# A change to a kernel

A Trainium2 kernel in raw Bass. Each change is traced through the code before it is run; then its result is given, and at the end why.

## The inputs

From the reference program:

~~~python
D_MODEL = 1024
BATCH = 1
SEQ = 512
DEPTH = 2
HEAD_DIM = 64
N_HEADS_A = 8
N_HEADS_B = 8
N_KV_HEADS_B = 2
DILATED_BRANCHES = ((128, 1), (512, 4), (2048, 16))
WINDOW_B = 128
REL_BUCKETS = 32
REL_MAX_DIST = 1024
N_REL_HEADS = N_HEADS_A + N_HEADS_B
D_ATTN_IN = (3 * N_HEADS_A + N_HEADS_B + 2 * N_KV_HEADS_B) * HEAD_DIM
D_ATTN_OUT = (N_HEADS_A + N_HEADS_B) * HEAD_DIM
RWKV_HEAD = 64
RWKV_HEADS = D_MODEL // RWKV_HEAD
DECAY_LORA = 64
AAA_LORA = 64
GATE_LORA = 128
D_FF = 4 * D_MODEL
N_ATTN_LAYERS = (DEPTH + 1) // 2
N_RWKV_LAYERS = DEPTH // 2
NORM_EPS = 1e-6
GN_EPS = 64e-5
NEG_INF = -1e30
F32 = jnp.float32
DEPTH_2 = 1
PLE_DIM = 256
S5_WIDTH = 512
S5_GROUP = 16
S5_GROUPS = S5_WIDTH // S5_GROUP
S5_STATE = 64
S5_DT_MIN = 1e-3
S5_DT_MAX = 1e-1
LRU_WIDTH = 1280
LRU_HEADS = 10
LRU_HEAD_DIM = LRU_WIDTH // LRU_HEADS
LRU_C = 8.0
CONV_WIDTH = 4
IN_COLS = 2 * S5_WIDTH + 2 * LRU_WIDTH + 2 * D_MODEL
_drawn_inputs = setup_inputs
def setup_inputs(seed=0):
    out = dict(first_inputs(seed))
    for name, value in second_inputs(seed + 1).items():
        if name != "x":
            out[name + "_2"] = value
    return out
def setup_inputs(seed=0):
    import zlib
    import numpy as np
    out = dict(_drawn_inputs(seed))
    spreads = {}
    factors = {'attn_sink': 8.0,
     'rk_gn_b': 4.613,
     'rk_w1': 5.709,
     'rk_w2': 6.013,
     's5_a_re_2': 64.0,
     's5_a_im_2': 37.576,
     's5_log_dt_2': 45.056,
     's5_b_re_2': 52.864,
     's5_b_im_2': 54.632,
     's5_c_re_2': 52.768,
     's5_c_im_2': 51.952,
     'conv_b_2': 5.697,
     'lru_b_a_2': 44.761,
     'lru_b_x_2': 8.0,
     'g_post_2': 2.849}
    for name, (base, spread) in spreads.items():
        noise = np.random.default_rng([zlib.crc32(name.encode()), seed]).standard_normal(out[name].shape)
        drawn = base * np.exp(spread * noise) if base else spread * noise
        out[name] = __import__('jax').numpy.asarray(drawn.astype(out[name].dtype))
    for name, factor in factors.items():
        out[name] = (out[name] * factor).astype(out[name].dtype)
    return out
~~~

## The kernel

This version passes the check below. Parts that the changes do not touch are left out, as marked.

~~~python
from contextlib import ExitStack
import numpy as np
import concourse.bass as bass
from concourse import mybir
P = 128
SEQ = 512
D = 1024
DT = D // P
FF = 4 * D
FT = FF // P
HEAD = 64
NORM_EPS = 1e-6
GN_EPS = 64e-5
NEG = -1e30
ARENA = 30800
UPB = 8
RING = 4
AHEAD = 2
BLOCK = UPB * P
CH = 64
# ... lines 21 to 24 left out
XT = S5W // P
LRUW = 1280
LT = LRUW // P
# ... lines 28 to 36 left out
PAD = SEQ + 2
# ... lines 38 to 43 left out
DENSE = [
    ("qk", 13, DT), ("v", 5, DT), ("attn_out", DT, DT),
    ("up0a", FT // 2, DT), ("down0a", DT, FT // 2), ("up0b", FT // 2, DT), ("down0b", DT, FT // 2),
    ("lora_w", 1, DT), ("lora_a", 1, DT), ("lora_g", 2, DT),
    ("r", DT, DT), ("k", DT, DT), ("rv", DT, DT), ("o", DT, DT),
    ("up1a", FT // 2, DT), ("down1a", DT, FT // 2), ("up1b", FT // 2, DT), ("down1b", DT, FT // 2),
# ... lines 50 to 56 stand in the diff
    for name, n, k in DENSE:
        first_block[name], first_tile[name] = len(last_tile), tile
        units = n * k
        for b in range(-(-units // UPB)):
            last = min(units, (b + 1) * UPB) - 1
            last_tile.append(tile + last // k + 1)
            split += name in SPLIT
# ... lines 64 to 66 left out
FIRST_BLOCK, FIRST_TILE, LAST_TILE, SPLIT_COUNT = plan()
# ... lines 68 to 87 left out
def constants():
# ... lines 89 to 101 left out
    def level(rows_first, l):
        w = 1 << l
        same = (row // (2 * w)) == (col // (2 * w))
        low, high = (row, col) if rows_first else (col, row)
# ... lines 106 to 128 left out
def program(nc, t, out, stop=None):
    ctx = ExitStack()
    with ctx:
        def sb(name, width):
            return ctx.enter_context(nc.sbuf_tensor(name, [P, width], F32))
        sems = {}
        def sem(name):
            if name not in sems:
                sems[name] = ctx.enter_context(nc.semaphore(name))
            return sems[name]
        def rounded(name, buf, width, first=0):
            return nc.alloc_sbuf_tensor_at(name, [P, width], F32R, offset=nc.lookup_mloc(buf).addr + 4 * first)
        ring = sb("ring", RING * BLOCK)
        ring_lo = rounded("ring_lo", ring, RING * BLOCK)
        ring_hi = ctx.enter_context(nc.sbuf_tensor("ring_hi", [P, RING * BLOCK], F32R))
        h = sb("h", DT * SEQ)
        u = sb("u", DT * PAD)
        u_lo = rounded("u_lo", u, DT * PAD)
# ... lines 147 to 153 left out
        arena = sb("arena", ARENA)
        ps = ctx.enter_context(nc.psum_tensor("ps", [P, 8 * SEQ], F32))
        lines_dram = nc.dram_tensor("bias_lines", [16, 2 * SEQ], F32)
        top = [0]
# ... lines 158 to 162 left out
        def take_rounded(name, width):
            take(width)
            return rounded(name, arena, width, top[0] - width)
        def take_parts(name, width):
            value, low = take(width), rounded(name + "_lo", arena, width, top[0] - width)
            return value, low, take_rounded(name + "_hi", width)
        def bank(b, width=SEQ):
            return ps[:, b * SEQ:b * SEQ + width]
        def tile(buf, i):
            return buf[:, bass.ts(i, SEQ)]
        def u_tile(i, shift=0):
            return u[:, bass.ds(i * PAD + 1 + shift, SEQ)]
        def u_lo_tile(i):
            return u_lo[:, bass.ds(i * PAD + 1, SEQ)]
# ... lines 177 to 180 left out
        def square_tile(n, x):
            return u_tile(x) if n % 2 else sq[:, x % 2 * SEQ:(x % 2 + 1) * SEQ]
# ... lines 183 to 189 left out
        def derived(at, n=1):
            return der[:, at:at + n]
        wbuf = take(DT * SEQ)
        stage0 = top[0]
# ... lines 194 to 196 left out
        attnT = take(DT * SEQ)
# ... lines 198 to 202 left out
        pt_sb = [take(SEQ) for _ in range(2)]
        o_tok = [take(P) for _ in range(2)]
# ... lines 205 to 216 stand in the diff
        kk = take(DT * SEQ)
        kTr = take(DT * SEQ)
# ... lines 219 to 222 left out
        pair0 = top[0]
        mixb = [take(DT * SEQ) for _ in range(2)]
        top[0] = pair0
        spare = [u[:, n * SEQ:(n + 1) * SEQ] for n in range(DT)]
        spare += [take(SEQ) for _ in range((ARENA - top[0]) // SEQ - 2)]
        names = ["al", "ro", "ka", "be", "kd", "g", "L", "Ma", "Mb", "Mr", "T", "TT", "X", "LM"]
        R = [dict(zip(names, spare[len(names) * d:])) for d in range(2)]
        vt, v_st = sq[:, 0:SEQ], sq[:, SEQ:2 * SEQ]
        st_w = [take(CH) for _ in range(2)]
        st_u = [take(CH) for _ in range(2)]
        st_s = [[take(CH) for _ in range(2)] for _ in range(2)]
# ... lines 234 to 239 stand in the diff
        gs = take(DT * SEQ)
        gl = take(DT * SEQ)
        lrux = take(LT * LPAD)
        free0 = [take(SEQ) for _ in range((ARENA - top[0]) // SEQ)]
        sgt = free0[0:2]
        s5b = u[:, 0:2 * ST * P]
        free1 = [tile(wbuf, n) for n in range(DT)] + free0
        V = [dict(zip(["A", "B", "S", "C", "v1", "v2", "v3", "v4"], free1[8 * n:])) for n in range(2)]
        conv = [u[:, n * SEQ:(n + 1) * SEQ] for n in range(DT)] + [tile(s5x, n) for n in range(2)]
        rate = [tile(wbuf, n) for n in range(DT)] + [tile(s5x, n) for n in range(2, 4)]
        i_t, root, fa, fb = free0[0:2], free0[2:4], free0[4:6], free0[6:8]
        pT = s5g[:, 0:2 * SEQ]
        def tmp(n):
            return arena[:, tmp0 + n * ST:tmp0 + (n + 1) * ST]
        y_ready, y_taken = sem("y_ready"), sem("y_taken")
        landed = [sem(f"weights_landed_{s}") for s in range(RING)]
        block = ctx.enter_context(nc.Block())
        @block.sync
        def _(sp):
            def stream(first, end):
                b = first
                while b < end:
                    step, m = None, 1
                    while b >= RING and b + RING * (m + 1) <= end:
                        now = [LAST_TILE[b + RING * m + j - RING] for j in range(RING)]
                        was = [LAST_TILE[b + RING * (m - 1) + j - RING] for j in range(RING)]
# ... lines 266 to 269 left out
                    if m >= 2:
                        with sp.Fori(0, m) as i:
                            for j in range(RING):
                                sp.wait_ge(y_ready, i * step + LAST_TILE[b + j - RING])
                                slot = (b + j) % RING
                                sp.dma_start(ring[:, slot * BLOCK:(slot + 1) * BLOCK],
                                             t["wall"][bass.ds(i * RING + b + j, 1)].rearrange("a p n -> (a p) n")
                                             ).then_inc(landed[slot], 16)
                        b += RING * m
                    else:
                        if b >= RING:
                            sp.wait_ge(y_ready, LAST_TILE[b - RING])
                        slot = b % RING
                        sp.dma_start(ring[:, slot * BLOCK:(slot + 1) * BLOCK], t["wall"][b]).then_inc(landed[slot], 16)
# ... lines 284 to 322 left out
        def _(pe):
            def dense(name, rhs, steps=1, rhs_ready=None, first=0, count=None):
                n, k = SHAPE[name]
                per = n // steps
                b0, t0 = FIRST_BLOCK[name], FIRST_TILE[name]
                def step(i):
                    for j in range(per):
                        if t0 + j >= 2:
                            pe.wait_ge(y_taken, i * per + (t0 + j - 1))
                        for x in range(k):
                            unit = j * k + x
                            b = b0 + unit // UPB
                            if unit % UPB == 0 or x == 0:
                                if name in SPLIT:
                                    pe.wait_ge(sem("weights_split"), i * (per * k // UPB) + SPLIT_COUNT[b])
                                else:
                                    rounds = per * k // UPB // RING if steps > 1 else 0
                                    pe.wait_ge(landed[b % RING], i * (16 * rounds) + 16 * (b // RING + 1))
                            if rhs_ready is not None:
                                rhs_ready(j, x)
                            at = (b % RING) * BLOCK + unit % UPB * P
                            if name in SPLIT:
                                high, low = rhs(x)
                                y, w_hi, w_lo = bank((t0 + j) % 2), ring_hi[:, at:at + P], ring_lo[:, at:at + P]
                                nc.tensor.matmul(y, w_hi, high, start=x == 0, stop=False)
                                nc.tensor.matmul(y, w_hi, low, start=False, stop=False)
                                mm = nc.tensor.matmul(y, w_lo, high, start=False, stop=x == k - 1)
                                continue
                            mm = nc.tensor.matmul(bank((t0 + j) % 2), ring[:, at:at + P], rhs(x),
                                                  start=x == 0, stop=x == k - 1)
                        mm.then_inc(y_ready, 1)
                if steps == 1:
                    step(0)
                else:
                    assert per % 2 == 0 and per * k % (UPB * RING) == 0
                    with pe.Fori(0, steps) as i:
                        step(i)
            def mean_square(n):
                for x in range(DT):
                    pe.wait_ge(sem("sq_ready"), DT * n + x + 1)
                    if x == 0 and n:
# ... lines 364 to 371 stand in the diff
                mm = nc.tensor.matmul(bank(5 + half)[0:16, :], rel_sb, onehot[:, half * SEQ:(half + 1) * SEQ],
                                      start=True, stop=True)
# ... lines 374 to 392 stand in the diff
                def place(n):
# ... lines 394 to 413 left out
                def values(n):
# ... lines 415 to 418 left out
                    for x in range(4):
                        at = x * 640 + e * HEAD
                        v = vtok[:, bass.ds(i * P + at, HEAD)] if half == 0 else vtok[:, at + 512:at + 512 + HEAD]
                        mm = nc.tensor.matmul(bank(6 + n % 2, HEAD),
                                              pt_sb[n % 2][:, x * P:(x + 1) * P], v, start=x == 0, stop=x == 3)
                    mm.then_inc(sem("o_ready"), 1)
                def turn_out(m):
                    pe.wait_ge(sem("o_taken"), i * 16 + (2 * m + 2))
                    if m >= 2:
                        pe.wait_ge(sem("ot_taken"), i * 8 + m)
                    nc.tensor.transpose(bank(m % 2, P), o_tok[m % 2], const("ident")
                                        ).then_inc(sem("ot_ready"), 1)
                pe.wait_ge(sem("ot_taken"), i * 8 + 1)
# ... lines 432 to 440 left out
                        turn_out((n - 3) // 2)
# ... lines 442 to 456 stand in the diff
            mlp(0, 2)
# ... lines 458 to 460 left out
            for m, (name, waits) in enumerate([("lora_w", 1), ("lora_a", 1), ("lora_g", 1), ("r", 1), ("k", 1), ("rv", 1)]):
                dense(name, lambda x: tile(mixb[m % 2], x),
# ... lines 463 to 472 left out
            def each(out, lhsT, rhs):
                pe.nop(nofuse=True)
                for c in range(NCH):
                    for e in range(2):
                        rows, at = slice(e * HEAD, (e + 1) * HEAD), slice(c * CH, (c + 1) * CH)
                        mm = nc.tensor.matmul(out[rows, at], lhsT[rows, at], rhs[rows, at], start=True, stop=True)
                return mm
            def each_turned(out, a):
                pe.nop(nofuse=True)
                for c in range(NCH):
                    for e in range(2):
                        rows, at = slice(e * HEAD, (e + 1) * HEAD), slice(c * CH, (c + 1) * CH)
                        mm = nc.tensor.matmul(out[rows, at], a[rows, at], const("eye", 0, CH)[rows, :],
                                              start=True, stop=True)
                return mm
            with pe.Fori(0, DT) as i:
# ... lines 489 to 493 left out
                A, B, C, O = [[bank(4 * d + x) for d in range(2)] for x in range(4)]
# ... lines 495 to 520 left out
                for l in range(1, LEVELS):
# ... lines 522 to 527 left out
                    for d in range(2):
                        n = 2 * (l - 1) + d
                        pe.wait_ge(sem("x_taken"), i * 10 + (n + 1))
                        mm = each(B[d], R[d]["TT"], R[d]["X"])
                        if l < LEVELS - 1:
                            mm = each(C[d], R[d]["X"], R[d]["TT"])
                        mm.then_inc(sem("dt_ready"), 1)
                for j in range(NCH):
                    for d in range(2):
                        n = 2 * j + d
                        c = j if d == 0 else NCH - 1 - j
                        at = slice(c * CH, (c + 1) * CH)
# ... lines 540 to 544 left out
                        for e in range(2):
                            rows = slice(e * HEAD, (e + 1) * HEAD)
                            mm = nc.tensor.matmul(A[d][rows, 0:CH], R[d]["Ma"][rows, at], vt[rows, at],
                                                  start=True, stop=j == 0)
                            if j:
                                mm = nc.tensor.matmul(A[d][rows, 0:CH], R[d]["al"][rows, at], st_s[d][j % 2][rows, :],
                                                      start=False, stop=True)
                        mm.then_inc(sem("w_ready"), 1)
                    for d in range(2):
                        n = 2 * j + d
                        c = j if d == 0 else NCH - 1 - j
                        at = slice(c * CH, (c + 1) * CH)
                        pe.wait_ge(sem("w_taken"), i * 16 + (n + 1))
                        pe.nop(nofuse=True)
                        for e in range(2):
                            rows = slice(e * HEAD, (e + 1) * HEAD)
                            mm = nc.tensor.matmul(B[d][rows, 0:CH], R[d]["T"][rows, at], st_w[d][rows, :],
                                                  start=True, stop=True)
                        mm.then_inc(sem("u_ready"), 1)
                    for d in range(2):
                        n = 2 * j + d
                        c = j if d == 0 else NCH - 1 - j
                        at = slice(c * CH, (c + 1) * CH)
                        pe.wait_ge(sem("u_taken"), i * 16 + (n + 1))
                        pe.nop(nofuse=True)
                        if j < NCH - 1:
                            for e in range(2):
# ... lines 572 to 574 left out
                                mm = nc.tensor.matmul(C[d][rows, 0:CH], R[d]["ka"][rows, at], vt[rows, at],
                                                      start=False, stop=True)
                            mm.then_inc(sem("s_ready_rw"), 1)
                        for e in range(2):
                            rows = slice(e * HEAD, (e + 1) * HEAD)
                            nc.tensor.matmul(O[d][rows, at], st_u[d][rows, :], R[d]["Mb"][rows, at],
                                             start=True, stop=False)
                            mm = nc.tensor.matmul(O[d][rows, at], vt[rows, at], R[d]["Mr"][rows, at],
                                                  start=False, stop=j == 0)
                            if j:
                                mm = nc.tensor.matmul(O[d][rows, at], st_s[d][j % 2][rows, :], R[d]["ro"][rows, at],
                                                      start=False, stop=True)
                        mm.then_inc(sem("o_ready_rw"), 1)
# ... lines 588 to 599 left out
            dense("o", lambda x: tile(rT, x))
            mean_square(5)
            if stop == "rwkv":
                return
            mlp(1, 6)
# ... lines 605 to 614 stand in the diff
                pe.wait_ge(sem("s5_turned"), 2 * (j + 1))
                m, rows = j // 4, slice(j % 4 * 32, j % 4 * 32 + 32)
# ... lines 617 to 631 left out
            dense("glu", lambda x: tile(s5x, x),
                  rhs_ready=lambda j, x: pe.wait_ge(sem("gelu_ready"), x + 1) if j == 0 else None)
            dense("w_bs", lambda x: tile(s5g, x),
                  rhs_ready=lambda j, x: pe.wait_ge(sem("s5_gated"), x + 1) if j == 0 else None)
            t0, b0 = FIRST_TILE["lru"], FIRST_BLOCK["lru"]
            for n in range(2 * LT):
                pe.wait_ge(y_taken, t0 + n - 1)
                if n % UPB == 0:
                    b = b0 + n // UPB
                    pe.wait_ge(landed[b % RING], 16 * (b // RING + 1))
                at = ((b0 + n // UPB) % RING) * BLOCK + n % UPB * P
                pe.wait_ge(sem("conv_ready"), n // 2 + 1)
                nc.tensor.matmul(bank((t0 + n) % 2), ring[:, at:at + P], conv[n // 2], start=True, stop=True
                                 ).then_inc(y_ready, 1)
            dense("w_bl", lambda x: tile(lrug, x),
                  rhs_ready=lambda j, x: pe.wait_ge(sem("lru_gated"), x + 1) if j == 0 else None)
            dense("w_out", lambda x: tile(gs, x),
# ... lines 649 to 651 left out
            dense("ple", lambda x: pT[:, x * SEQ:(x + 1) * SEQ])
            dense("gate", lambda x: tile(h, x),
                  rhs_ready=lambda j, x: pe.wait_ge(sem("h_ready"), 4 * DT + x + 1) if j == 0 else None)
        @block.scalar
        def _(act):
# ... lines 657 to 659 left out
                nc.scalar.activation(square_tile(n, x), src, ACT.Square).then_inc(sem("sq_ready"), 1)
            def split_high(b, i=0, step=0):
# ... lines 662 to 667 stand in the diff
                    act.wait_ge(sem("normed"), DT * n)
                nc.scalar.activation(rstd[:, :], bank(7), ACT.Sqrt, bias=const("eps", 0, 1)).then_inc(sem("rms_ready"), 1)
            def pre_norm(n):
                for x in range(DT):
                    if n == 0:
                        act.wait_ge(sem("x_loaded"), 16)
                    else:
# ... lines 675 to 682 stand in the diff
                root_mean(n)
            def take_tile(name, x, dst, func=ACT.Copy, **kw):
                act.wait_ge(y_ready, FIRST_TILE[name] + x + 1)
                nc.scalar.activation(dst, bank((FIRST_TILE[name] + x) % 2), func, **kw).then_inc(y_taken, 1)
# ... lines 687 to 695 left out
            act.wait_ge(sem("lam_abs"), 1)
            nc.scalar.activation(tmp(10)[:, 0:LT], tmp(9)[:, 0:LT], ACT.Exp, scale=-1.0).then_inc(sem("lam_exp"), 1)
# ... lines 698 to 708 stand in the diff
                    head = (2 * i + n % 2) if n < 8 else (i + 8 + 4 * (n % 2))
                    act.wait_ge(sem("max_ready"), i * 16 + (n + 1))
# ... lines 711 to 717 left out
                def output(n):
# ... lines 719 to 723 left out
                    nc.scalar.activation(o_tok[m % 2][:, n % 2 * HEAD:(n % 2 + 1) * HEAD],
                                         bank(6 + n % 2, HEAD), ACT.Copy,
                                         scale=small[:, 16 + r:17 + r]).then_inc(sem("o_taken"), 1)
                def turned(m):
                    act.wait_ge(sem("ot_ready"), i * 8 + (m + 1))
                    at = m % 4 * P + (4 * SEQ if m >= 4 else 0)
                    nc.scalar.activation(attnT[:, bass.ds(i * SEQ + at, P)], bank(m % 2, P)[:, ::-1],
                                         ACT.Copy).then_inc(sem("ot_taken"), 1)
# ... lines 732 to 736 left out
                        turned((n - 5) // 2)
                output(14)
# ... lines 739 to 745 stand in the diff
                act.wait_ge(sem("out_stored"), 16)
            if stop == "attn":
                finish()
                return
            def mlp(n, first_norm):
# ... lines 751 to 759 stand in the diff
                        for j in range(8):
                            split_high(b0 + j + AHEAD, i, 8)
# ... lines 762 to 764 left out
                            at = bass.ds(i * (8 * SEQ) + j * SEQ, SEQ)
                            nc.scalar.activation(mid_hi[:, at], mid[:, at], ACT.Copy).then_inc(sem("mid_high"), 1)
                    t0, b0 = FIRST_TILE[f"down{n}{part}"], FIRST_BLOCK[f"down{n}{part}"]
                    for x in range(DT):
                        for b in range(b0 + 2 * x + AHEAD, b0 + 2 * x + 2 + AHEAD):
                            if half == 0 or b < b0 + 2 * DT:
                                split_high(b)
                        if half == 0:
                            act.wait_ge(y_ready, t0 + x + 1)
                            nc.scalar.activation(tile(wbuf, x), bank((t0 + x) % 2), ACT.Copy).then_inc(y_taken, 1)
                        else:
                            act.wait_ge(y_taken, t0 + x + 1)
                            squares(first_norm + 1, x, tile(wbuf, x))
                root_mean(first_norm + 1)
# ... lines 779 to 784 left out
            for m, c in enumerate([1, 4, 5, 0, 2, 3]):
# ... lines 786 to 788 left out
                for x in range(DT):
                    if m == 0:
                        act.wait_ge(sem("normed"), 4 * DT + x + 1)
                    at = MU0 + c * DT + x
# ... lines 793 to 818 left out
            with act.Fori(0, DT) as i:
# ... lines 820 to 828 left out
                for d in range(2):
                    act.wait_ge(sem("z_ready"), i * 6 + (5 + d))
                    nc.scalar.activation(R[d]["g"], bank(4 + d), ACT.Copy).then_inc(sem("z_taken"), 1)
# ... lines 832 to 839 left out
                for ready, _, name, d in copies:
                    act.wait_ge(sem("scores_ready"), i * 15 + ready)
                    src = bank(4 * d + (2 if name == "ka" else 1))
                    nc.scalar.activation(R[d][name], src, ACT.Copy).then_inc(sem("copied_a"), 1)
                act.wait_ge(sem("scores_ready"), i * 15 + 15)
                nc.scalar.activation(vt, bank(3), ACT.Copy).then_inc(sem("copied_a"), 1)
                for n in range(2 * (LEVELS - 1)):
                    act.wait_ge(sem("x_ready"), i * 10 + (n + 1))
                    nc.scalar.activation(R[n % 2]["X"], bank(4 * (n % 2)), ACT.Copy).then_inc(sem("x_taken"), 1)
                for n in range(2 * NCH):
                    act.wait_ge(sem("w_ready"), i * 16 + (n + 1))
                    nc.scalar.activation(st_w[n % 2], bank(4 * (n % 2), CH), ACT.Copy).then_inc(sem("w_taken"), 1)
                for d in range(2):
                    act.wait_ge(sem("o_ready_rw"), i * 16 + (15 + d))
                    nc.scalar.activation(R[d]["L"], bank(4 * d + 3), ACT.Copy).then_inc(sem("o_copied"), 1)
# ... lines 855 to 861 left out
            take_out("o", 5, kTr)
            if stop == "rwkv":
                finish()
                return
            mlp(1, 6)
# ... lines 867 to 879 stand in the diff
                    if len(gated) >= 2:
# ... lines 881 to 886 left out
                if name == "s5x":
                    nc.scalar.activation(tile(s5x, x), src, ACT.Copy).then_inc(y_taken, 1)
                elif name == "lrux":
                    nc.scalar.activation(lrux[:, x * LPAD + CONV - 1:(x + 1) * LPAD], src, ACT.Copy).then_inc(y_taken, 1)
# ... lines 891 to 896 left out
                nc.scalar.activation(v["S"], v["A"], ACT.Sin, scale=TWO_PI).then_inc(sem("s5_sine"), 1)
# ... lines 898 to 902 left out
            t0 = FIRST_TILE["glu"]
# ... lines 904 to 926 left out
            take_out("w_out", 9)
# ... lines 928 to 939 left out
        def _(dve):
            V_ = nc.vector
            steps = [0]
            def link(ins):
                steps[0] += 1
                ins.then_inc(sem("param_step"), 1)
                dve.wait_ge(sem("param_step"), steps[0])
            def normalise(n, g, x_of, out_of):
# ... lines 948 to 950 left out
                for x in range(DT):
                    V_.scalar_tensor_tensor(out=out_of(x), in0=x_of(x), scalar=col(g[0], g[1] + x), in1=rstd[:, :],
# ... lines 953 to 958 stand in the diff
            dve.wait_ge(sem("lines_ready"), 1)
            for half in range(2):
                at = slice(half * SEQ, (half + 1) * SEQ)
                V_.tensor_tensor(line_sb[:, at], bank(5 + half)[0:16, :], line_const[:, at], ALU.add
# ... lines 963 to 973 left out
            for part in TURN_PARTS:
                link(STT(out=th, in0=tmp(3), scalar=-part, in1=th, op0=ALU.mult, op1=ALU.add))
# ... lines 976 to 981 left out
            link(TT(derived(PHL, ST), tmp(4), derived(PHH, ST), ALU.subtract))
# ... lines 983 to 1013 left out
            link(TT(cout[:, :, 0, :], ca, cb, ALU.subtract))
# ... lines 1015 to 1034 left out
            link(TT(mu0, cs("mu_prev", 6 * DT), cs("mu_next", 6 * DT), ALU.add))
            TS(mu0, mu0, -1.0, 1.0, ALU.mult, ALU.add).then_inc(sem("mu_ready"), 1)
# ... lines 1037 to 1042 stand in the diff
                    head = (2 * i + e) if n < 8 else (i + 8 + 4 * e)
                    r = n % 4
# ... lines 1045 to 1067 left out
                for n in range(16):
                    biased(n)
                    if n >= 1:
                        denominator(n - 1)
# ... lines 1072 to 1085 stand in the diff
                        for j in range(8):
                            at = bass.ds(i * (8 * SEQ) + j * SEQ, SEQ)
                            dve.wait_ge(sem("relu_ready"), i * 8 + (done + j + 1))
                            TT(mid[:, at], bank((t0 + j) % 2), relu[j % 2], ALU.mult).then_inc(y_taken, 1)
                            dve.wait_ge(sem("mid_high"), i * 8 + (done + j + 1))
                            TT(mid_lo[:, at], mid[:, at], mid_hi[:, at].bitcast(F32), ALU.subtract).then_inc(sem("mid_split"), 1)
                t0 = FIRST_TILE[f"down{n}b"]
                for x in range(DT):
                    dve.wait_ge(y_ready, t0 + x + 1)
                    TT(tile(wbuf, x), tile(wbuf, x), bank((t0 + x) % 2), ALU.add).then_inc(y_taken, 1)
                post_norm(first_norm + 1, ("norm_g", (g + 1) * DT))
# ... lines 1097 to 1100 left out
            dve.wait_ge(sem("normed"), 5 * DT)
            dve.wait_ge(sem("pads_zeroed"), 2)
            for m, c in enumerate([1, 4, 5, 0, 2, 3]):
                for x in range(DT):
                    dve.wait_ge(sem("mix_started"), m * DT + x + 1)
                    STT(out=tile(mixb[m % 2], x), in0=u_tile(x, -1), scalar=col("mu_prev", c * DT + x),
                        in1=tile(mixb[m % 2], x), op0=ALU.mult, op1=ALU.add).then_inc(sem("mix_half"), 1)
                for x in range(DT):
                    dve.wait_ge(sem("mix_half"), m * DT + x + 1)
                    STT(out=tile(mixb[m % 2], x), in0=u_tile(x, 1), scalar=col("mu_next", c * DT + x),
# ... lines 1111 to 1122 left out
            with dve.Fori(0, DT) as i:
                def ends(a, d):
                    return chunks(a)[:, :, CH - 1] if d == 0 else chunks(a)[:, :, 0]
                for d in range(2):
                    r = R[d]
                    dve.wait_ge(sem("z_taken"), i * 6 + (1 + d))
                    src, dst = (r["al"], r["ro"]) if d == 0 else (r["al"][:, ::-1], r["ro"][:, ::-1])
                    V_.tensor_tensor_scan(dst, const("carry", 0, SEQ), src, 0.0, ALU.mult, ALU.add
                                          ).then_inc(sem("decay_scanned"), 1)
                for d in range(2):
                    r = R[d]
                    dve.wait_ge(sem("decay_scanned"), i * 2 + (d + 1))
                    TT(r["al"], r["ro"], r["al"], ALU.subtract).then_inc(sem("decay_summed"), 1)
# ... lines 1136 to 1194 left out
                for d in range(2):
                    dve.wait_ge(sem("mean_ready"), i * 2 + (d + 1))
                    TT(R[d]["L"], R[d]["L"], bank(4 * d), ALU.subtract).then_inc(sem("o_centered"), 1)
# ... lines 1198 to 1212 left out
            mlp(1, 6, 6)
# ... lines 1214 to 1219 stand in the diff
                dst = tile(s5g, n - XT) if n < 2 * XT else tile(lrug, n - 2 * XT - LT)
                dve.wait_ge(sem("silu_sigmoid"), gates + 1)
                if n in (XT, 2 * XT + LT):
                    dve.wait_ge(y_taken, t0 + n)
                TT(dst, bank((t0 + n) % 2), sgt[gates % 2], ALU.mult).then_inc(y_taken, 1)
                gates += 1
            def phase(j):
# ... lines 1227 to 1230 left out
                else:
                    dve.wait_ge(y_taken, FIRST_TILE["glu"])
# ... lines 1233 to 1235 left out
                link(TT(a, a, b, ALU.subtract))
                link(STT(out=a, in0=iota, scalar=der[:, PHL + j:PHL + j + 1], in1=a, op0=ALU.mult, op1=ALU.add))
                link(TS(b, a, ROUND, -ROUND, ALU.add, ALU.add))
                TT(a, a, b, ALU.subtract).then_inc(sem("s5_phase"), 1)
# ... lines 1240 to 1312 left out
        def _(pool):
            G = nc.gpsimd
            up = u[:, :].rearrange("p (t n) -> p t n", t=DT)
            G.memset(up[:, :, 0:1], 0.0).then_inc(sem("pads_zeroed"), 1)
            G.memset(up[:, :, PAD - 1:PAD], 0.0).then_inc(sem("pads_zeroed"), 1)
            G.memset(small[:, 48:49], 0.0).then_inc(sem("ot_taken"), 1)
            G.memset(small[:, 49:50], 0.0).then_inc(sem("pair_done"), 1)
            def split_low(b, i=0, step=0):
                slot = slice(b % RING * BLOCK, (b % RING + 1) * BLOCK)
                pool.wait_ge(sem("weights_high"), i * step + SPLIT_COUNT[b])
                G.tensor_tensor(ring_lo[:, slot], ring[:, slot], ring_hi[:, slot].bitcast(F32), ALU.subtract
                                ).then_inc(sem("weights_split"), 1)
            def split_stream(first, end):
                assert (end - first) % RING == 0
                with pool.Fori(0, (end - first) // RING) as i:
                    for j in range(RING):
                        split_low(first + j, i, RING)
            def add_out(n, buf=wbuf):
# ... lines 1331 to 1336 stand in the diff
                G.tensor_copy(k_st, kT[:, bass.ts(i, SEQ)]).then_inc(sem("k_staged"), 1)
# ... lines 1338 to 1343 stand in the diff
            split_stream(FIRST_BLOCK["up0a"], FIRST_BLOCK["lora_w"])
            add_out(3)
# ... lines 1346 to 1374 left out
                    G.tensor_tensor(chunks(r["TT"]), chunks(r["L"]), mask("level", d * LEVELS), ALU.mult
                                    ).then_inc(sem("tt_masked"), 1)
                    pool.wait_ge(sem("tt_masked"), i * 2 + (1 + d))
                    G.tensor_tensor(chunks(r["TT"]), chunks(r["TT"]), eye, ALU.add).then_inc(sem("t_started"), 1)
# ... lines 1379 to 1399 left out
            split_stream(FIRST_BLOCK["up1a"], FIRST_BLOCK["w_in"])
# ... lines 1401 to 1406 stand in the diff
            for j in range(ST):
# ... lines 1408 to 1411 left out
                G.tensor_tensor(v["v3"], v["v3"], v["v4"], ALU.subtract).then_inc(sem("s5_back"), 1)
# ... lines 1413 to 1418 left out
                G.tensor_tensor(v["v1"], v["v1"], v["v2"], ALU.subtract).then_inc(sem("s5_turned"), 1)
# ... lines 1420 to 1436 left out
def tiles(a):
    return np.ascontiguousarray(a.reshape(-1, P, a.shape[1]).transpose(1, 0, 2).reshape(P, -1))
def lay_out(**inputs):
# ... lines 1440 to 1444 left out
    qk = np.concatenate([wi[:, 0:na], wi[:, 3 * na:4 * na][:, order], wi[:, na:2 * na], wi[:, 4 * na:4 * na + P]], axis=1)
# ... lines 1446 to 1448 left out
    glu = a["w_glu_2"][0]
    glu = np.concatenate([glu[:, o + x * P:o + (x + 1) * P] for x in range(XT) for o in (S5W, 0)], axis=1)
    lru = np.stack([w[0, n] for n in range(LT) for w in (a["lru_w_a_2"], a["lru_w_x_2"])])[:, None]
    w_in = units(a["w_in_2"][0])
# ... lines 1453 to 1460 left out
        for part, at in (("a", slice(0, half)), ("b", slice(half, FF))):
# ... lines 1462 to 1508 left out
~~~

## The check

Each version is built for the chip and then run in the instruction-level simulator with its race detector on. The run must end, and the outputs must be finite and agree with the reference within bounds. A version can fail by a data race, a semaphore race, a deadlock, NaN or inf, wrong values, a read of memory that it has not written, or a refusal by the build. The simulator fills memory that was never written with NaN and refuses most reads of bytes that still belong to an earlier tile.

## Change 1, to the kernel above

~~~diff
--- before.py
+++ after.py
@@ -50,7 +50,7 @@
     ("w_in", 40, DT), ("w_in_end", 2 * XT + 2 * LT + 2 * DT - 40, DT), ("glu", 2 * XT, XT), ("w_bs", DT, XT),
     ("lru", 2 * LT, 1), ("w_bl", DT, LT), ("w_out", DT, DT), ("ple", DT, PLE // P), ("gate", DT, DT),
 ]
-SPLIT = {"up0a", "down0a", "up0b", "down0b", "up1a", "down1a", "up1b", "down1b"}
+SPLIT = {"qk", "v", "attn_out", "w_in", "w_in_end", "up0a", "down0a", "up0b", "down0b", "up1a", "down1a", "up1b", "down1b"}
 def plan():
     first_block, first_tile, last_tile, split_count = {}, {}, [], []
     tile = split = 0
@@ -205,12 +205,15 @@
         line_sb, line_const = attnT[0:16, 0:2 * SEQ], attnT[0:16, 2 * SEQ:4 * SEQ]
         rel_sb, onehot = attnT[0:32, 4 * SEQ:4 * SEQ + 16], attnT[0:32, 5 * SEQ:7 * SEQ]
         bias0 = stage0 + (DT + 5 + DT) * SEQ + 4 * 640
+        attn_u_hi = take_rounded("attn_u_hi", DT * SEQ)
+        attnT_lo = rounded("attnT_lo", arena, DT * SEQ, bias0 - DT * SEQ)
+        attnT_hi = rounded("attnT_hi", arena, DT * SEQ, top[0] - DT * SEQ)
         s5_in = arena[:, bias0:bias0 + ST * 64]
         s5_t = [arena[:, bias0 + ST * (64 + 32 * n):bias0 + ST * (96 + 32 * n)] for n in range(2)]
         tmp0 = bias0 + ST * 128
         top[0] = stage0
         mid, mid_lo, mid_hi = take_parts("mid", FT // 2 * SEQ)
-        u_hi = take_rounded("mlp_u_hi", DT * SEQ)
+        mlp_u_hi = take_rounded("mlp_u_hi", DT * SEQ)
         relu = [take(SEQ) for _ in range(2)]
         top[0] = stage0
         rT = wbuf
@@ -234,6 +237,7 @@
         st_p = [take(CH) for _ in range(2)]
         p_end = [take(NCH) for _ in range(2)]
         top[0] = stage0
+        in_u_hi = rounded("in_u_hi", arena, DT * SEQ)
         s5x = take(XT * SEQ)
         s5g = take(XT * SEQ)
         lrug = take(LT * SEQ)
@@ -364,8 +368,8 @@
                         pe.wait_ge(sem("rms_ready"), n)
                     nc.tensor.matmul(bank(7), const("mean"), square_tile(n, x),
                                      start=x == 0, stop=x == DT - 1).then_inc(sem("sq_used"), 1)
-            def normed_tile(n):
-                return lambda j, x: pe.wait_ge(sem("normed"), DT * n + x + 1) if j == 0 else None
+            def split_tile(n):
+                return lambda j, x: pe.wait_ge(sem("u_split"), DT * n + x + 1) if j == 0 else None
             pe.wait_ge(sem("rel_loaded"), 16)
             pe.wait_ge(sem("onehot_loaded"), 16)
             for half in range(2):
@@ -374,19 +378,23 @@
             mm.then_inc(sem("lines_ready"), 1)
             pe.wait_ge(sem("consts_loaded"), 16)
             mean_square(0)
-            dense("qk", u_tile, rhs_ready=normed_tile(0))
+            dense("qk", lambda x: (tile(attn_u_hi, x), u_lo_tile(x)), rhs_ready=split_tile(0))
             t0, b0 = FIRST_TILE["v"], FIRST_BLOCK["qk"]
             for j in range(5):
                 pe.wait_ge(y_taken, t0 + j - 1)
                 first = SHAPE["qk"][0] * DT + j * DT
                 b = b0 + first // UPB
-                pe.wait_ge(landed[b % RING], 16 * (b // RING + 1))
+                pe.wait_ge(sem("weights_split"), SPLIT_COUNT[b])
                 for tok in range(4):
                     for x in range(DT):
                         at = (b % RING) * BLOCK + x * P
-                        mm = nc.tensor.matmul(bank((t0 + j) % 2)[:, tok * P:(tok + 1) * P],
-                                              u[:, x * PAD + 1 + tok * P:x * PAD + 1 + (tok + 1) * P],
-                                              ring[:, at:at + P], start=x == 0, stop=x == DT - 1)
+                        y = bank((t0 + j) % 2)[:, tok * P:(tok + 1) * P]
+                        high = attn_u_hi[:, x * SEQ + tok * P:x * SEQ + (tok + 1) * P]
+                        low = u_lo[:, x * PAD + 1 + tok * P:x * PAD + 1 + (tok + 1) * P]
+                        w_hi, w_lo = ring_hi[:, at:at + P], ring_lo[:, at:at + P]
+                        nc.tensor.matmul(y, high, w_hi, start=x == 0, stop=False)
+                        nc.tensor.matmul(y, high, w_lo, start=False, stop=False)
+                        mm = nc.tensor.matmul(y, low, w_hi, start=False, stop=x == DT - 1)
                 mm.then_inc(y_ready, 1)
             pe.wait_ge(y_taken, FIRST_TILE["attn_out"])
             with pe.Fori(0, 4) as i:
@@ -442,15 +450,16 @@
                 values(15)
                 turn_out(7)
             pe.wait_ge(sem("ot_taken"), 33)
-            dense("attn_out", lambda x: tile(attnT, x))
+            dense("attn_out", lambda x: (tile(attnT_hi, x), tile(attnT_lo, x)),
+                  rhs_ready=lambda j, x: pe.wait_ge(sem("attn_split"), x + 1) if j == 0 else None)
             mean_square(1)
             if stop == "attn":
                 return
             def mlp(n, first_norm):
                 mean_square(first_norm)
                 for half, part in enumerate("ab"):
-                    dense(f"up{n}{part}", lambda x: (tile(u_hi, x), u_lo_tile(x)), steps=2, rhs_ready=lambda j, x: (
-                        pe.wait_ge(sem("u_split"), DT * n + x + 1) if j == 0 else None))
+                    dense(f"up{n}{part}", lambda x: (tile(mlp_u_hi, x), u_lo_tile(x)), steps=2,
+                          rhs_ready=split_tile(n + 1))
                     dense(f"down{n}{part}", lambda x: (tile(mid_hi, x), tile(mid_lo, x)), steps=4, rhs_ready=lambda j, x: (
                         pe.wait_ge(sem("mid_split"), FT * n + FT // 2 * half + x + 1) if j == 0 else None))
                 mean_square(first_norm + 1)
@@ -605,10 +614,8 @@
             if stop == "mlp1":
                 return
             mean_square(8)
-            for x in range(DT):
-                pe.wait_ge(sem("normed"), DT * 8 + x + 1)
-            dense("w_in", u_tile, steps=5)
-            dense("w_in_end", u_tile)
+            dense("w_in", lambda x: (tile(in_u_hi, x), u_lo_tile(x)), steps=5, rhs_ready=split_tile(3))
+            dense("w_in_end", lambda x: (tile(in_u_hi, x), u_lo_tile(x)))
             pe.wait_ge(sem("s5b_landed"), 16)
             pe.wait_ge(y_taken, FIRST_TILE["glu"])
             def s5_out(j):
@@ -662,6 +669,10 @@
                 slot = slice(b % RING * BLOCK, (b % RING + 1) * BLOCK)
                 act.wait_ge(landed[b % RING], i * (16 * step // RING) + 16 * (b // RING + 1))
                 nc.scalar.activation(ring_hi[:, slot], ring[:, slot], ACT.Copy).then_inc(sem("weights_high"), 1)
+            def split_u_high(n, u_hi):
+                for x in range(DT):
+                    act.wait_ge(sem("normed"), n * DT + x + 1)
+                    nc.scalar.activation(tile(u_hi, x), u_tile(x), ACT.Copy).then_inc(sem("u_high"), 1)
             def root_mean(n):
                 act.wait_ge(sem("sq_used"), DT * (n + 1))
                 if n:
@@ -675,8 +686,10 @@
                         act.wait_ge(sem("h_ready"), (n // 2 - 1) * DT + x + 1)
                     squares(n, x, tile(h, x))
                 root_mean(n)
-            def take_out(name, n, dst=wbuf):
+            def take_out(name, n, dst=wbuf, splits=False):
                 for x in range(DT):
+                    if splits and x + AHEAD < DT:
+                        split_high(FIRST_BLOCK[name] + x + AHEAD)
                     act.wait_ge(y_ready, FIRST_TILE[name] + x + 1)
                     squares(n, x, bank((FIRST_TILE[name] + x) % 2))
                     nc.scalar.activation(tile(dst, x), bank((FIRST_TILE[name] + x) % 2), ACT.Copy).then_inc(y_taken, 1)
@@ -698,11 +711,17 @@
             act.wait_ge(sem("lines_summed"), 2)
             act.dma_start(lines_dram[:, :], line_sb).then_inc(sem("lines_stored"), 16)
             pre_norm(0)
-            for x in range(DT):
+            for b in range(AHEAD):
+                split_high(b)
+            split_u_high(0, attn_u_hi)
+            for x in range(DT):
+                split_high(x + AHEAD)
                 take_tile("qk", x, tile(qT, x), scale=float(HEAD) ** -0.5)
             for x in range(5):
+                split_high(DT + x + AHEAD)
                 take_tile("qk", DT + x, tile(kT, x))
             for x in range(5):
+                split_high(DT + 5 + x + AHEAD)
                 take_tile("v", x, vtok.rearrange("p (t n) -> p t n", t=4)[:, :, x * P:(x + 1) * P])
             with act.Fori(0, 4) as i:
                 def exponent(n):
@@ -739,7 +758,10 @@
                 turned(6)
                 output(15)
                 turned(7)
-            take_out("attn_out", 1)
+            act.wait_ge(sem("ot_taken"), 33)
+            for x in range(DT):
+                nc.scalar.activation(tile(attnT_hi, x), tile(attnT, x), ACT.Copy).then_inc(sem("attn_high"), 1)
+            take_out("attn_out", 1, splits=True)
             def finish():
                 act.wait_ge(sem("h_ready"), {"attn": 8, "mlp": 16, "rwkv": 24, "mlp1": 32}[stop])
                 act.dma_start(out, h[:, :]).then_inc(sem("out_stored"), 16)
@@ -751,9 +773,7 @@
                 for b in range(AHEAD):
                     split_high(FIRST_BLOCK[f"up{n}a"] + b)
                 pre_norm(first_norm)
-                for x in range(DT):
-                    act.wait_ge(sem("normed"), first_norm * DT + x + 1)
-                    nc.scalar.activation(tile(u_hi, x), u_tile(x), ACT.Copy).then_inc(sem("u_high"), 1)
+                split_u_high(first_norm, mlp_u_hi)
                 for half, part in enumerate("ab"):
                     t0, b0 = FIRST_TILE[f"up{n}{part}"], FIRST_BLOCK[f"up{n}{part}"]
                     with act.Fori(0, 2) as i:
@@ -867,13 +887,18 @@
             if stop == "mlp1":
                 finish()
                 return
+            for b in range(AHEAD):
+                split_high(FIRST_BLOCK["w_in"] + b)
             pre_norm(8)
+            split_u_high(8, in_u_hi)
             tiles = ([("s5x", x) for x in range(XT)] + [("s5g", x) for x in range(XT)]
                      + [("lrux", x) for x in range(LT)] + [("lrug", x) for x in range(LT)]
                      + [("gs", x) for x in range(DT)] + [("gl", x) for x in range(DT)])
             t0 = FIRST_TILE["w_in"]
             gated = []
             for n, (name, x) in enumerate(tiles):
+                if n + AHEAD < len(tiles):
+                    split_high(FIRST_BLOCK["w_in"] + n + AHEAD)
                 act.wait_ge(y_ready, t0 + n + 1)
                 src = bank((t0 + n) % 2)
                 if name in ("s5g", "lrug"):
@@ -953,6 +978,10 @@
                                             op0=ALU.mult, op1=ALU.mult).then_inc(sem("normed"), 1)
             def pre_norm(n, g):
                 normalise(n, g, lambda x: tile(h, x), u_tile)
+            def split_u_low(n, u_hi):
+                for x in range(DT):
+                    dve.wait_ge(sem("u_high"), n * DT + x + 1)
+                    TT(u_lo_tile(x), u_tile(x), tile(u_hi, x).bitcast(F32), ALU.subtract).then_inc(sem("u_split"), 1)
             def post_norm(n, g, buf=wbuf):
                 normalise(n, g, lambda x: tile(buf, x), lambda x: tile(buf, x))
             dve.wait_ge(sem("line_const_loaded"), 16)
@@ -1037,6 +1066,7 @@
             link(TS(der[:, OMKA:OMKA + DT], cs("k_a", DT), -1.0, 1.0, ALU.mult, ALU.add))
             V_.tensor_copy(small[:, 40:41], der[:, OMKA:OMKA + 1]).then_inc(sem("s5c_ready"), 1)
             pre_norm(0, ("norm_g", 0))
+            split_u_low(0, attn_u_hi)
             with dve.Fori(0, 4) as i:
                 def biased(n):
                     half, qi, e = n // 8, n % 8 // 2, n % 2
@@ -1072,14 +1102,15 @@
                         turned(n - 1)
                 denominator(15)
                 turned(15)
+            for x in range(DT):
+                dve.wait_ge(sem("attn_high"), x + 1)
+                TT(tile(attnT_lo, x), tile(attnT, x), tile(attnT_hi, x).bitcast(F32), ALU.subtract).then_inc(sem("attn_split"), 1)
             post_norm(1, ("norm_g", DT))
             if stop == "attn":
                 return
             def mlp(n, first_norm, g):
                 pre_norm(first_norm, ("norm_g", g * DT))
-                for x in range(DT):
-                    dve.wait_ge(sem("u_high"), n * DT + x + 1)
-                    TT(u_lo_tile(x), u_tile(x), tile(u_hi, x).bitcast(F32), ALU.subtract).then_inc(sem("u_split"), 1)
+                split_u_low(n + 1, mlp_u_hi)
                 for half, part in enumerate("ab"):
                     t0, done = FIRST_TILE[f"up{n}{part}"], n * FT + half * FT // 2
                     with dve.Fori(0, 2) as i:
@@ -1214,6 +1245,7 @@
             if stop == "mlp1":
                 return
             pre_norm(8, ("g_pre", 0))
+            split_u_low(3, in_u_hi)
             t0 = FIRST_TILE["w_in"]
             gates = 0
             for n in list(range(XT, 2 * XT)) + list(range(2 * XT + LT, 2 * XT + 2 * LT)):
@@ -1331,6 +1363,8 @@
                 for x in range(DT):
                     pool.wait_ge(sem("normed"), n * DT + x + 1)
                     G.tensor_tensor(tile(h, x), tile(h, x), tile(buf, x), ALU.add).then_inc(sem("h_ready"), 1)
+            for b in range(FIRST_BLOCK["attn_out"] + AHEAD):
+                split_low(b)
             with pool.Fori(0, 4) as i:
                 pool.wait_ge(y_taken, FIRST_TILE["attn_out"])
                 pool.wait_ge(sem("ot_taken"), i * 8 + 1)
@@ -1338,6 +1372,8 @@
                 for half in range(2):
                     by_block = qT[:, bass.ds(i * SEQ + half * 4 * SEQ, SEQ)].rearrange("p (b s) -> p b s", s=P)
                     G.tensor_copy(q_st[half].rearrange("p (b s) -> p b s", s=P)[:, :, ::-1], by_block).then_inc(sem("q_staged"), 1)
+            for b in range(FIRST_BLOCK["attn_out"] + AHEAD, FIRST_BLOCK["up0a"]):
+                split_low(b)
             add_out(1)
             if stop == "attn":
                 return
@@ -1401,6 +1437,7 @@
             add_out(7)
             if stop == "mlp1":
                 return
+            split_stream(FIRST_BLOCK["w_in"], FIRST_BLOCK["glu"])
             pool.wait_ge(sem("rms_ready"), 9)
             pool.wait_ge(y_ready, FIRST_TILE["w_in"])
             G.memset(lrux.rearrange("p (t n) -> p t n", t=LT)[:, :, 0:CONV - 1], 0.0).then_inc(sem("conv_zeroed"), 1)
~~~

### Trace

1. Hunks in order.
- `SPLIT` gains qk, v, attn_out, w_in, w_in_end, which shifts `SPLIT_COUNT`.
- Arena: `attn_u_hi` is taken; `attnT_lo` lies at `bias0 - DT*SEQ`; `attnT_hi` aliases `attn_u_hi`; `u_hi` becomes `mlp_u_hi`.
- `in_u_hi = rounded("in_u_hi", arena, DT * SEQ)`, offset 0.
- PE: `split_tile` waits on `u_split`; qk, v, attn_out, up, w_in use three matmuls on hi/lo parts; v waits `weights_split`; attn_out waits `attn_split`.
- ACT: `split_u_high`, `splits` in `take_out`, `split_high` beside the qk/v/attn_out/w_in takes, `attnT_hi` copies raising `attn_high`.
- DVE: `split_u_low(0)`, `(n+1)`, `(3)`; `attnT_lo` subtraction raising `attn_split`.
- Pool: `split_low` over attention blocks, `split_stream` over w_in.

2. Block numbers. With k = 8 = UPB one block is one tile. qk: blocks 0–12, v: 13–17, attn_out: 18–25, up0a from 26. `SPLIT_COUNT[b] = b + 1` there. w_in plus w_in_end: 2·4 + 2·10 + 2·8 = 44 blocks, 44 tiles; `44 % RING == 0` meets the assert in `split_stream`.

3. Do ACT and Pool split every block once, in order? ACT: 0, 1; then 2–9, 10–14, 15–19; `take_out` gives 18 + x + 2 for x = 0..5, so 20–25; `mlp` continues at 26, 27. Pool: `range(18 + 2)` = 0–19, then 20–25, then the stream from 26. For w_in: ACT gives W, W+1, then W+2..W+43; Pool W..W+43. `weights_high` and `weights_split` agree with `SPLIT_COUNT`. `AHEAD` blocks after down0b stay guarded by the unchanged `b < b0 + 2 * DT`.

4. Deadlock on the ring? Block b is loaded after `y_ready >= LAST_TILE[b-4]` = b − 3. ACT trip x needs block x + 2 landed, so tiles up to x − 2 done; those need splits already issued. x = 0: block 2, no wait. x = 7: block 9 needs y_ready 6, tile 5 needs split 5, long issued. Last v trip: block 19 needs y_ready 16, tile 15, available. Blocks 20, 21 land after tiles 16, 17. `take_out` x = 2 wants block 22, needing tile 18, whose split came earlier. Pool finishes block 19 before its `Fori`, which ACT supplies before its last v take. No cycle.

5. Overwrite of `ring_hi`/`ring_lo`. `split_high(b)` waits `landed`, the DMA waits `y_ready` of tile b − 4, raised by the last matmul reading that slot. The Trainium skill, page "PSUM — Partial Sum Buffer", states that matmuls start and complete in program order, so all earlier reads of the slot are done. Pool follows through `weights_high`. Closed.

6. `u_high`/`u_split` counts. Four rounds of 8: attention 1–8, mlp0 9–16, mlp1 17–24, w_in 25–32. PE waits `split_tile(0)`, `(1)`, `(2)`, `(3)`: 8n + x + 1, matching DVE's `n * DT + x + 1`. w_in in `Fori(0, 5)`: per = 8, step `per*k//UPB` = 8, asserts 8 % 2 and 64 % 32 hold. The removed `normed` waits are covered by normed → u_high → u_split.

7. Does the in-place `u_lo` write break another reader of `u`? `u_lo` aliases `u`. After norm 0, PE reads only `u_lo` and `attn_u_hi`; the v loop has no wait of its own but follows qk's waits up to 8. Odd-n squares into `u_tile(x)` for norm 1 and 9 come after `y_ready` of later tiles. After norm 8, `conv` reuses `u` behind waits in left-out lines that already had to follow w_in matmuls; their exact form is not printed.

8. Where do the attention buffers sit? `stage0` = 4096. `bias0` = 4096 + 21·512 + 2560 = 17408. With qT 4096, kT 2560, vtok 2560 and attnT 4096 in that order, attnT ends at 17408, so `attnT_lo` aliases `attnT`, an in-place low part like `u_lo`. The order of the takes is in left-out lines; the formula fits the printed `attnT = take(...)` as the fourth.

9. Does `attn_u_hi` fit, and does it overlap the parameter scratch? It starts at the top after `o_tok`; the bias and staging buffers between are not printed, so the sum against 30800 cannot be formed. 13392 words lie above `bias0`. The scratch `s5_in`, `s5_t`, `tmp` runs from `bias0` for ST·128 plus some multiples of ST; with ST = 16 that is 2048 plus a few hundred words, while `pt_sb` and `o_tok` alone take 1280 and k_st, two q_st add about 1536, placing `attn_u_hi` above 20224. DVE does the parameter work before `pre_norm(0)`, and ACT's write waits on `normed`, raised afterwards on DVE; the `link` waits chain the earlier DVE steps to completion.

10. `attnT_hi` over `attn_u_hi`. PE's last read is v tile 17; ACT waited `y_ready` 18 in `take_tile("v", 4)`. Closed. ACT reads `attnT`, written by its own `turned`; `act.wait_ge(sem("ot_taken"), 33)` = 1 + 32 covers every write. DVE writes `attnT_lo` tile x after `attn_high` x + 1, so ACT's read finished; PE waits `attn_split` x + 1. The DVE work just before, `turned(15)`, touches no attnT on printed lines. `attn_high`, `attn_split` are each raised 8 times by one engine.

11. `in_u_hi` at arena offset 0 is `wbuf`. Last reader: Pool `add_out(7)` reading `wbuf` tile x, raising `h_ready`. ACT `pre_norm(8)` waits `h_ready` 24 + x + 1 up to 32 before `split_u_high(8, ...)`. ACT's own squares read of `wbuf` completed before `normed` 65 through sq_ready. Closed on the write side.

12. Who overwrites `wbuf` while PE still reads `in_u_hi`? `free1` starts with the `wbuf` tiles, so `V[0]` is `wbuf`; `rate` too. PE reads until tile W + 43. DVE's `phase(j)` follows a gate loop that ends at n = 27, tiles 28–43 remain. The printed branch `else: dve.wait_ge(y_taken, FIRST_TILE["glu"])` orders after all w_in tiles, and reads as the branch for the first phases (the `if` waiting on reuse for later j); the `if` is in left-out lines 1227–1230. y_taken reaching that value means tile W + 43 was taken, hence its matmuls finished. ACT and Pool uses of V follow `s5_phase`. `rate` belongs to the later lru stage.

13. v accumulation. Four groups share one bank, each `start=x == 0`, sequentially in disjoint columns. The same PSUM page says a first matmul clears bits, not data, so finished groups keep their sums. Operands: float32r in SBUF on both sides, [128,128] stationary; offsets are multiples of 4 bytes. The column offset `x*PAD + 1` is odd for a float32r stationary `low`; the Trainium skill gives only element alignment, which is met. The unrounded-view question is answered by writers: ACT writes `attn_u_hi`, DVE writes `u_lo`, each under its float32r name.

14. Values. hi·hi + hi·lo + lo·hi omits only lo·lo, small against the result.

15. Weighing. Counts balance, no cycle was found, and each new alias has a printed closing wait. The riskiest access is `in_u_hi` over `wbuf` against `V[0]`, closed by `dve.wait_ge(y_taken, FIRST_TILE["glu"])`; next is arena space for `attn_u_hi`, not computable. The forecast is a pass.

Verdict before the run: it passes the check (chance of passing: 66 in 100).

### Result

The version passed the check.

## Why change 1 passed

A near version failed with a data race:

~~~text
RaceCondition: Single-core race (core 0)
READ(arena) without proper synchronization with prior op WRITE(arena) which is Activation instruction #286, but this READ is only synchronized with Activation instructions through #285.
Prior Instruction I-7038 : ACT Activation out=[dt.float32@arena_set:R[Activation_tmp_7036][[30800, 128], [1, 128]]] in=[dt.float32@ps_set+639:[[4096, 128], [-1, 128]], 0, 1, 0] func=ActivationFunctionType.Copy  update:S[ot_taken]++1
Current Instruction I-7048 : ACT Activation out=[dt.float32r@attnT_hi_53_set+3584:[[4096, 128], [1, 512]]] in=[dt.float32@arena_set+16896:[[30800, 128], [1, 512]], 0, 1, 0] func=ActivationFunctionType.Copy  update:S[attn_high]++1
~~~

From that version to this one:

~~~diff
--- before.py
+++ after.py
@@ -759,4 +759,5 @@
                 output(15)
                 turned(7)
+            act.wait_ge(sem("ot_taken"), 33)
             for x in range(DT):
                 nc.scalar.activation(tile(attnT_hi, x), tile(attnT, x), ACT.Copy).then_inc(sem("attn_high"), 1)
~~~

The new copy loop on the Scalar engine reads `tile(attnT, x)` right after `turned(7)`, and `turned` writes `attnT` on that same engine. In the earlier kernel the printed reader was PE, behind `pe.wait_ge(sem("ot_taken"), 33)`. The change adds a reader whose writer sits earlier in its own queue, and `act.wait_ge(sem("ot_taken"), 33)` orders the two: one increment from the Pool memset plus 4 trips of 8 `turned` calls gives 33, so every write has completed.

The near version lacks that line. I-7038 is a `turned` copy: reversed PSUM read at `ps_set+639` = 512 + 127, so bank 1 and odd m, raising `ot_taken`; likely `turned(7)` of the last trip, which writes `attnT` columns 3·512 + 384 + 2048 = 3968 to 4095, inside tile 7. I-7048 writes `attnT_hi` at 3584 = 7·512, tile 7, and reads `arena` at 16896 = 17408 − 512, the last tile of `attnT`.

The deciding rule comes from the message: the read was synchronised with Activation instructions only through #285, the write is #286, so queue order alone does not count. The Trainium skill, page "VectorE: DVE Perf Modes", reports stale same-engine reads on trn2 for consecutive instructions without a semaphore; this pair is not adjacent, and its behaviour on a chip is not run.

The trace in hindsight. Step 10 decided it, counting 1 + 32 = 33 for `ot_taken` as the guard on the same-engine read of `attnT`. 

Steps 7, 8, 9 and 12 rested on left-out lines: step 8 on guessed sizes for qT, kT and vtok, step 9 on a guessed ST and staging sizes, step 12 on the unseen `if` of `phase`. The message supports step 8: the read at 16896 is tile 7 of a buffer ending at 17408, so `attnT_lo` aliases `attnT`. The pass settles the arena space for `attn_u_hi` and, in the simulator, the reuse of `wbuf` under `in_u_hi`, which step 15 ranked riskiest.

To carry over. In raw Bass, when a change gives a buffer a new reader on the engine that wrote it, as with these high-part copies, check for a wait on that engine that covers the write, directly (here the writer's completion semaphore at its full count, including any initial increment from another engine) or through another engine's semaphore, or for an explicit drain; the wait of the old reader on another engine does not by itself cover the new one.
